# A change to a kernel

A Trainium2 kernel in raw Bass. Each change is traced through the code before it is run; then its result is given, and at the end why.

## The inputs

From the reference program:

~~~python
D_MODEL = 1024
BATCH = 1
SEQ = 512
DEPTH = 1
CHUNK = 64
MIX_WIDTH = D_MODEL
CONV_W = MIX_WIDTH // 2
LRU_W = MIX_WIDTH - CONV_W
N_CONV_HEADS = 8
N_LRU_HEADS = 8
CONV_HD = CONV_W // N_CONV_HEADS
LRU_HD = LRU_W // N_LRU_HEADS
SHORT_CONV_K = 3
LRU_CONV_K = 4
LRU_C = 8.0
N_IN = 3 * CONV_W + 2 * LRU_W
PEER_HEADS = 8
PEER_TOPK = 16
N_KEYS = 128
N_EXPERTS = N_KEYS * N_KEYS
PEER_DK = 128
PEER_DK_HALF = PEER_DK // 2
PEER_BLOCK = 128
EPS = 1e-6
Q_BLOCK = 128
A_HEADS = 8
A_HEAD_DIM = 64
A_WIDTH = A_HEADS * A_HEAD_DIM
B_HEADS = 8
B_Q_RANK = 256
B_KV_RANK = 128
B_NOPE = 64
B_ROPE = 32
B_V_DIM = 64
B_WIDTH = B_HEADS * B_V_DIM
ROPE_BASE = 10000.0
FFN_HIDDEN = 2816
NORM_EPS = 1e-6
NEG_INF = -1e30
IN_SIZES = (A_WIDTH, A_WIDTH, A_WIDTH, A_HEADS, B_Q_RANK, B_KV_RANK, B_ROPE, D_MODEL, D_MODEL)
IN_WIDTH = 3 * A_WIDTH + A_HEADS + B_Q_RANK + B_KV_RANK + B_ROPE + 2 * D_MODEL
_drawn_inputs = setup_inputs
def setup_inputs(seed=0):
    out = dict(first_inputs(seed))
    for name, value in second_inputs(seed + 1).items():
        if name != "x":
            out[name + "_2"] = value
    return out
def setup_inputs(seed=0):
    import zlib
    import numpy as np
    out = dict(_drawn_inputs(seed))
    spreads = {}
    factors = {'norm1_g': 4.772,
     'conv_b_b': 2.77,
     'b_r': 8.0,
     'b_i': 8.0,
     'gn_a': 8.0,
     'gn_b': 8.0,
     'norm2_g': 6.252,
     'norm_mix_g_2': 3.368,
     'q_a_norm_g_2': 8.0,
     'kv_a_norm_g_2': 8.0,
     'b_gate_2': 8.0,
     'norm_ffn_g_2': 6.956}
    for name, (base, spread) in spreads.items():
        noise = np.random.default_rng([zlib.crc32(name.encode()), seed]).standard_normal(out[name].shape)
        drawn = base * np.exp(spread * noise) if base else spread * noise
        out[name] = __import__('jax').numpy.asarray(drawn.astype(out[name].dtype))
    for name, factor in factors.items():
        out[name] = (out[name] * factor).astype(out[name].dtype)
    return out
~~~

## The kernel

This version passes the check below. Parts that the changes do not touch are left out, as marked.

~~~python
import math
from contextlib import ExitStack
import numpy as np
import concourse.bass as bass
from concourse import mybir
F32 = mybir.dt.float32
F32R = mybir.dt.float32r
I32 = mybir.dt.int32
U32 = mybir.dt.uint32
ALU = mybir.AluOpType
ACT = mybir.ActivationFunctionType
AX_X = mybir.AxisListType.X
P = 128
T = 512
D = 1024
KD = D // P
TB = T // P
# ... lines 18 to 20 left out
HEADS = 8
# ... lines 22 to 24 left out
N_KEYS = 128
# ... lines 26 to 68 left out
def two_pi_parts(scale, bits, n):
    rest, parts = 2 * math.pi * scale, []
# ... lines 71 to 79 left out
    def inc(self, key):
        self.count += self.step
        if self.counting:
            assert key not in self.values, key
            self.values[key] = self.count
        assert self.values[key] == self.count, key
        return self.sem, self.step
# ... lines 87 to 96 left out
        self.tensors, self.order, self.at = tensors, [], {}
    def take(self, key):
        self.at[key] = len(self.order) % len(self.tensors)
# ... lines 100 to 139 left out
def build(nc, a, out_cols, values, counting):
    with ExitStack() as ctx:
        def sb(name, shape, dt=F32, scope=ctx):
            return scope.enter_context(nc.sbuf_tensor(name, shape, dt))
# ... lines 144 to 162 left out
        zeros_stored = [signal(f"zeros{tb}_stored", 16) for tb in range(SCATTERED)]
# ... lines 164 to 169 left out
        x_put_aside = [signal(f"x{k}_put_aside", 16) for k in range(KD)]
        x_returned = [signal(f"x{k}_returned", 16) for k in range(KD)]
        gate_stored = [signal(f"gate{i}_stored", 16) for i in range(4)]
# ... lines 173 to 177 left out
        q_rot_landed = [signal(f"q_rot{i}_landed", 16) for i in range(2)]
        k_twice = [signal(f"k_twice{i}_landed", 16) for i in range(2)]
        out_stored = signal("out_stored", 16)
        banks = Banks([ctx.enter_context(nc.psum_tensor(f"bank{i}", [P, T], F32)) for i in range(N_BANKS)])
        stat_bank = ctx.enter_context(nc.psum_tensor("bank_stat", [P, T], F32))
        columns = sb("columns", [P, N_COLUMNS])
        consts = sb("consts", [P, N_CONSTS])
        scope = ExitStack()
# ... lines 186 to 191 stand in the diff
        scope = ExitStack()
        latent_kv_hi = sb("latent_kv_hi", [P, T], F32R, scope)
        latent_kv_lo = sb("latent_kv_lo", [P, T], F32R, scope)
        scope.close()
        v_b_lo = sb("v_b_lo", [P, TB, 512], F32R)
        ada = sb("ada", [P, 48])
        gain2 = sb("gain2", [P, KD])
        ada_sum = sb("ada_sum", [P, 48])
# ... lines 200 to 204 left out
        zeros = sb("zeros", [P, P])
        gain_mix = sb("gain_mix", [P, KD])
        gate_bias = sb("gate_bias", [P, 16])
        table = sb("rotation_table", [P, T])
# ... lines 209 to 211 left out
        scope = ExitStack()
# ... lines 213 to 238 left out
        scope.close()
        scope = ExitStack()
        hidden = [sb(f"hidden{i}", [P, GROUP, T], F32, scope) for i in range(2)]
        route = ExitStack()
# ... lines 243 to 265 left out
        keys = stage[1][:].rearrange("p g j t -> p (g j t)")[:, 0:HEADS * N_KEYS].rearrange("p (h n) -> p h n", h=HEADS)
        route.close()
# ... lines 268 to 273 left out
        scope.close()
# ... lines 275 to 280 left out
        att = ExitStack()
        h_scale = sb("h_scale", [P, T], F32, att)
        ident_r = sb("ident_r", [P, P], F32R, att)
        causal_r = sb("causal_r", [P, P], F32R, att)
        pick_r = sb("pick_r", [P, HEADS], F32R, att)
        bias_r = sb("key_bias", [P, T], F32R, att)
        stats = sb("att_stats", [P, 64, 3], F32, att)
        k_rot = sb("k_rot", [P, T], F32R, att)
        cosine = sb("cosine", [P, T], F32, att)
        scope = ExitStack()
        v_a_hi = sb("v_a_hi", [P, TB, 512], F32R, scope)
# ... lines 292 to 307 stand in the diff
        small = sb("small", [P, T], F32, early)
        qk = sb("qk", [P, 2, T], F32, early)
        k_turned = sb("k_turned", [P, 2, T], F32, early)
        forget_rows = sb("forget", [P, 5, T], F32, early)
        early.close()
        prob_hi = [sb(f"prob_hi{i}", [P, 13, P], F32R, scope) for i in range(2)]
        prob_lo = [sb(f"prob_lo{i}", [P, 13, P], F32R, scope) for i in range(2)]
        early = ExitStack()
        k_mask = sb("k_mask", [TB, T], F32, early)
        early.close()
        early = ExitStack()
        rot_hi = sb("rot_hi", [P, 2, T], F32R, early)
# ... lines 320 to 330 stand in the diff
        att.close()
        forget = forget_rows[0:HEADS]
        latent_hi = [latent_q_hi[:, 0, :], latent_q_hi[:, 1, :], latent_kv_hi[:]]
# ... lines 334 to 342 stand in the diff
        scope = ExitStack()
        f_hi = sb("ffn_hi", [P, FFN_TILES, T], F32R, scope)
        f_lo = sb("ffn_lo", [P, FFN_TILES, T], F32R, scope)
        silu = sb("silu", [P, 2, T], F32, scope)
        ffn_scale = sb("ffn_scale", [P, T], F32, scope)
        scope.close()
        def const(name):
# ... lines 350 to 366 left out
        ADA_AT = {column: j for j, column in enumerate(ADA_ORDER) if column is not None}
        ADA_BEFORE = {j: max([i for i in range(j) if ADA_ORDER[i] is not None], default=None) for j in range(48)}
# ... lines 369 to 376 left out
        def beside_u(g):
            return KEPT <= g < N_GROUPS - 1
        STEPS = HEADS * TB // 2 + 3
        GATE_AT = [{2 * n: [(n, 0)] for n in range(8)}, {}]
        for n in range(8):
            GATE_AT[0][2 * n + 1] = [(n, 1)]
        for n in range(9, 16):
# ... lines 384 to 392 stand in the diff
            return slice(64 * (h % 2), 64 * (h % 2) + 64)
        def lo_rows(h):
            return hi_rows(h + 1)
        UNITS = [(kind, h, i) for kind in (0, 1) for h in range(HEADS) for i in range(TB)]
        block_over = {}
        ROUTED_AT = [[None] * HEADS + list(range(ROUTE_STEPS - HEADS))]
        for tb in range(1, TB):
# ... lines 400 to 415 left out
        def tensor():
            M = nc.tensor
            def take(key):
                bank = banks.take(key)
                before = banks.before(key)
                for done in (act, dve):
                    if before in done:
                        M.wait_ge(*done[before])
                return bank
            def partial(key, bank, n, m_hi, m_lo, tiles, start, stop, ready=None):
                hi, lo = w_hi[n % SPLIT], w_lo[n % SPLIT]
                M.wait_ge(*hi_done[n])
                for i, (c, k) in enumerate(tiles):
                    if ready:
                        for done in ready(k):
                            M.wait_ge(*done)
# ... lines 432 to 456 left out
            def spread(key, at, expanded_values=None):
                bank = take(key)
                for tb in range(TB):
                    r = rms[:, at + tb:at + tb + 1].broadcast_to([P, P]) if expanded_values is None \
# ... lines 461 to 500 left out
            for k in range(KD):
                for done in ready(k):
                    M.wait_ge(*done)
# ... lines 504 to 564 left out
            for h in range(HEADS + 1):
                if h < HEADS:
                    product(("q", h), BLOCK_AT["w_q", h], h_hi_tiles, h_lo_tiles, h_ready("h2") if h == 0 else None)
                if h:
                    M.wait_ge(*act["q", h - 1])
                    if h == 1:
                        M.wait_ge(*keys_landed["keys"])
                    for c in range(2):
                        bank = take(("score", h - 1, c))
                        for tb in range(TB):
                            ins = M.matmul(bank[:, tb * N_KEYS:(tb + 1) * N_KEYS],
                                           q_tile[64 * c:64 * c + 64, (h - 1) % 2, tb * P:(tb + 1) * P],
                                           keys[64 * c:64 * c + 64, h - 1, :], start=True, stop=True)
# ... lines 578 to 611 left out
            product(("latent", 0), BLOCK_AT["w_latent2", 0], h_hi_tiles, h_lo_tiles)
# ... lines 613 to 619 left out
            product(("latent", 1), BLOCK_AT["w_latent2", 1], h_hi_tiles, h_lo_tiles)
            M.wait_ge(*dve["x2_both"])
            spread("h_scale", 8)
            product(("latent", 2), BLOCK_AT["w_latent2", 2], h_hi_tiles, h_lo_tiles)
# ... lines 624 to 630 left out
            def queries(n):
                names = [("q_nope", p) for p in range(4)] if n == 0 else [("q_rope", 0), ("q_swap", 0), ("q_rope", 1), ("q_swap", 1)]
                b = BLOCK_AT["w_q_up", n]
                M.wait_ge(*hi_done[b])
                M.wait_ge(*lo_done(b))
                for key in names:
                    take(key)
                    at = key[1] if n == 0 else key[1] + (2 if key[0] == "q_swap" else 0)
                    for k in range(2):
                        ins = latent_product(key, b, k * 512 + at * P, k, k, k == 0, k == 1)
                    ins.then_inc(*pe.inc(key))
                block_over[b] = names[-1]
            for n in range(8):
                if n == 6:
                    M.wait_ge(*act["latent_hi", 1])
                    M.wait_ge(*dve["latent_lo", 1])
                    queries(1)
# ... lines 648 to 658 left out
            for n in range(4):
# ... lines 660 to 662 left out
                for kk in range(2):
                    k = 2 * n + kk
                    for tb, bank in enumerate(taken):
                        w = slice(kk * 512, kk * 512 + 512)
                        t = slice(tb * P, tb * P + P)
# ... lines 668 to 671 left out
            def keys_and_values(part):
                b = BLOCK_AT["w_kv_up", 0]
                M.wait_ge(*hi_done[b])
                M.wait_ge(*lo_done(b))
                if part == 0:
                    for p in range(HEADS // 2):
                        take(("kb", p))
                        latent_product(("kb", p), b, p * P, 0, 2, True, True).then_inc(*pe.inc(("kb", p)))
                else:
                    for tb in range(TB):
                        bank = take(("vb", tb))
                        t = slice(tb * P, tb * P + P)
                        three(bank[:], latent_kv_hi[:, t], latent_kv_lo[:, t], w_hi[b % SPLIT][:, 512:], w_lo[b % SPLIT][:, 512:],
                              True, True).then_inc(*pe.inc(("vb", tb)))
                    block_over[b] = ("vb", TB - 1)
            def gate_part(n, half):
# ... lines 688 to 696 left out
                    M.matmul(stat_bank[:], hi[:, k * P:(k + 1) * P], h_lo[:, k, :], start=k == 0, stop=False)
                    M.matmul(stat_bank[:], hi[:, k * P:(k + 1) * P], h_hi[:, k, :], start=False, stop=False)
                if half == 1:
                    M.wait_ge(*lo_done(b))
                    for k in range(KD):
                        ins = M.matmul(stat_bank[:], lo[:, k * P:(k + 1) * P], h_hi[:, k, :], start=False, stop=k == KD - 1)
                    ins.then_inc(*pe.inc(("gates", n)))
# ... lines 704 to 713 stand in the diff
                if u == HEADS * TB:
                    M.wait_ge(*dve["k_rot_lo"])
                if kind == 1 and i == 0:
                    M.wait_ge(*dve["kb", p])
                    M.wait_ge(*dve["q_nope", p])
                    M.wait_ge(*q_rot_landed[h // 4][h // 4])
# ... lines 720 to 728 stand in the diff
                        ins = M.matmul(bank[:, n - P:n], ident_r[:], causal_r[:], start=False, stop=True)
                    else:
                        ins = M.matmul(bank[:, 0:n], q_rot(h)[0:MASKED, q], k_rot[0:MASKED, 0:n], start=False, stop=True)
                    ins.then_inc(*pe.inc(("att", u + e)))
            def turn(u):
                kind, h, i = UNITS[u]
                bank = take(("att_turn", u))
# ... lines 736 to 739 left out
            def att_values(head_no):
# ... lines 741 to 746 left out
                pair = slice((h // 2) * P, (h // 2) * P + P)
                for kb in range(TB):
                    blocks = slice(4 * kb, 3 * kb + TB)
# ... lines 750 to 763 left out
            for kind in range(2):
                for step in range(STEPS):
# ... lines 766 to 768 left out
                    if kind == 0 and step == STEPS - 3:
                        keys_and_values(0)
# ... lines 771 to 773 left out
                    if kind == 1 and step == STEPS - 3:
                        spread("final", 0)
                    if kind == 1 and STEPS - 3 <= step < STEPS - 1:
                        branch("branch_a", step - (STEPS - 3), 0)
                    if step < STEPS - 3:
                        score(s)
                    if 2 <= step < STEPS - 1:
# ... lines 781 to 791 stand in the diff
                branch("branch_b", k, 8)
            for k in range(KD):
                product(("out2", k), BLOCK_AT["w_out2", k], tiles_of(merged_hi), tiles_of(merged_lo),
                        (lambda n: [act["merged_hi", n], dve["merged_lo", n]]) if k == 0 else None)
            for f in range(FFN_TILES):
                product(("ffn_gate", f), BLOCK_AT["w_ffn_gate", f], h_hi_tiles, h_lo_tiles, h_ready("h4") if f == 0 else None)
                if f == 0:
# ... lines 799 to 821 left out
        def scalar():
# ... lines 823 to 835 left out
            def root(key, at, n, width):
                S.activation(rms[:, at:at + n], stat_bank[:, at:at + n], ACT.Sqrt, bias=col("eps"),
                             scale=1.0 / width).then_inc(*act.inc(key))
# ... lines 839 to 892 left out
            for c in range(4):
                S.activation(u_fac[:, c, :], r_gate[:, c, :], ACT.Tanh, scale=decay[:, c:c + 1]).then_inc(*act.inc(("tanh", c)))
                S.wait_ge(*act["tanh", c])
                S.activation(r_gate[:, c, :], r_gate[:, c, :], ACT.Exp, scale=minus_decay[:, c:c + 1]) \
# ... lines 897 to 919 left out
            def head_expand(tiles):
                for c in tiles:
# ... lines 922 to 930 left out
                    S.activation(expanded[c % 2][:].rearrange("p (n d) -> p n d", d=HEAD_DIM),
                                 rms[:, at:at + 8].unsqueeze(2).broadcast_to([P, 8, HEAD_DIM]), ACT.Copy) \
# ... lines 933 to 1046 left out
            for i, g in enumerate(MIX_ORDER):
# ... lines 1048 to 1051 left out
                for k in range(KD):
# ... lines 1053 to 1055 left out
                    if i == len(MIX_ORDER) - 2 and k == KD - 1:
                        S.wait_ge(*dve["angle"])
                        S.activation(table[:], table[:], ACT.Sin).then_inc(*act.inc("sine"))
                    if i == len(MIX_ORDER) - 1:
# ... lines 1060 to 1062 left out
                        S.activation(h_hi[:, k, :], x[:, k, :], ACT.Copy, scale=gain_mix[:, k:k + 1]) \
                            .then_inc(*act.inc(("h3_hi", k)))
                        for s in range(2):
# ... lines 1066 to 1068 left out
                            S.activation(scaled[:, s, :] if first else square[:, s, :], x[:, k, :], ACT.Square,
                                         scale=col("final", k) if s else 1.0).then_inc(*act.inc(("x2_square", s, k)))
# ... lines 1071 to 1077 left out
            S.activation(r_new, r_new, ACT.Sqrt, bias=col("eps"), scale=1.0 / D).then_inc(*act.inc("x2_new"))
# ... lines 1079 to 1082 left out
            for t in range(2):
                S.wait_ge(*dve["latent", t])
                S.activation(square[:, t, :], latent[:, t, :], ACT.Square).then_inc(*act.inc(("latent_square", t)))
            def hi_of_latent(n):
                S.wait_ge(*dve["latent_scaled", n])
                if n == 2:
                    for k in range(4, KD):
                        S.wait_ge(*x_put_aside[k][k])
                S.activation(latent_hi[n], temporary(n % 2), ACT.Identity, bias=0.0).then_inc(*act.inc(("latent_hi", n)))
            def copy(key, dst, src, wait, scale=1.0):
                S.wait_ge(*wait)
                S.activation(dst, src, ACT.Copy, scale=scale).then_inc(*act.inc(key))
            for n in range(8):
                split_hi(BLOCK_AT["w_qk2", n] + 3)
                if n == 0:
                    S.wait_ge(*pe["q_sum"])
                    root("q_root", 12, TB, 2 * P)
                    S.wait_ge(*dve["latent", 2])
                    S.activation(square[:, 0, :], latent[:, 2, :], ACT.Square).then_inc(*act.inc(("latent_square", 2)))
# ... lines 1102 to 1108 left out
                for e in range(2):
                    h = 2 * (n % 4) + e
                    copy(("qk_hi", n) if e else ("qk_hi_even", n), (query if n < 4 else key_hi)[hi_rows(h), h, :],
                         qk[hi_rows(h), n % 2, :], dve["qk", n], ATT_SCALE_A if n < 4 else 1.0)
                if n >= 6:
                    copy(("rot_hi", n - 6), rot_hi[:, n - 6, :], turned_queries[n - 6][:, 0, :], dve["turned", n - 6], ATT_SCALE_B)
# ... lines 1115 to 1125 left out
                split_hi(BLOCK_AT["w_v2", n] + 3)
            copy("bias_hi", bias_r[0:HEADS, :], forget[:, 4, :], dve["key_bias"])
            for tb in range(TB):
                copy(("va", tb), v_a_hi[:, tb, :], banks["va", tb][:],
                     pe["va_block", 3], r_both[:, tb:tb + 1])
            split_hi(BLOCK_AT["w_gates2", 1] + 1)
            def keys_hi(pairs):
                for p in pairs:
# ... lines 1134 to 1141 stand in the diff
                for p in range(4):
                    for h in (2 * p, 2 * p + 1):
                        copy(("q_nope", p) if h % 2 else ("q_nope_even", p), query[hi_rows(h), h, :], banks["q_nope", p][hi_rows(h), :],
                             pe["q_nope", p], ATT_SCALE_B)
            def gate_2(n):
                S.wait_ge(*dve["gates", n])
                S.activation(gate_tile(n), gate_tile(n), ACT.Tanh, bias=gate_bias[:, n:n + 1], scale=0.5).then_inc(*act.inc(("gate_2", n)))
            def exponent(u):
# ... lines 1150 to 1154 left out
                S.activation(prob[u % 4][:, 0:n], banks["att", u][:, 0:n], ACT.Exp, bias=stats[:, u, 0:1],
                             accum_out=stats[:, u, 1:2]).then_inc(*act.inc(("att", u)))
# ... lines 1157 to 1162 left out
            def att_copy(head_no):
                kind, h = divmod(head_no, HEADS)
                r, tile = hi_rows(h), 4 * kind + h // 2
                if head_no == 0:
                    S.wait_ge(*rot_stored["masks"])
                if head_no < 14:
                    copy(("att_values", head_no), att_whole[tile][r, :], banks["att_values", head_no][r, :], pe["att_values", head_no])
                else:
                    copy(("att_hi", head_no), att_hi[r, tile, :], banks["att_values", head_no][r, :], pe["att_values", head_no])
            def att_tiles_hi(tiles):
                for tile in tiles:
                    copy(("att_hi_tile", tile), att_hi[:, tile, :], att_whole[tile], pe["gates", 15])
            for kind in range(2):
                for step in range(STEPS):
# ... lines 1177 to 1195 left out
                            split_hi(BLOCK_AT["w_gates2", n + 1] + 1)
                        elif n == 7:
                            split_hi(BLOCK_AT["w_kv_up", 0] + 1)
                        elif n == 15:
                            split_hi(BLOCK_AT["w_branch_a", 0] + 1)
                        else:
                            split_hi(BLOCK_AT["w_gates2", n + 1] + 1)
                    if kind == 0 and step == STEPS - 3:
# ... lines 1204 to 1210 stand in the diff
                    if kind == 1 and step == STEPS - 3:
                        S.wait_ge(*dve["gates", 15])
                        copy("final", final_rstd[:], banks["final"][:], pe["final"])
# ... lines 1214 to 1220 stand in the diff
                split_hi(BLOCK_AT["w_branch_b", m2] + 3)
                for n in range(2):
                    k = 2 * m2 + n
                    S.wait_ge(*dve["merged", k])
                    S.activation(merged_hi[:, k, :], merged[:, k, :], ACT.Copy, scale=0.5).then_inc(*act.inc(("merged_hi", k)))
            for k in range(KD):
                split_hi(BLOCK_AT["w_out2", k] + 3)
                S.wait_ge(*dve["x3", k])
                S.activation(h_hi[:, k, :], x[:, k, :], ACT.Copy, scale=col("norm_ffn", k)).then_inc(*act.inc(("h4_hi", k)))
# ... lines 1230 to 1252 left out
        def vector():
# ... lines 1254 to 1279 left out
            def ada_tile(j):
                V.wait_ge(*ada_landed[ada_slot(j)][j])
                if ADA_BEFORE[j] is not None:
                    V.wait_ge(*dve["ada", ADA_BEFORE[j]])
                V.tensor_tensor_reduce(out=ada_scratch[:], in0=ada_raw[ada_slot(j)], in1=c_act[:], scale=1.0, scalar=0.0,
# ... lines 1285 to 1294 left out
            def low(key, dst, tmp, hi, shift=None):
                if shift is None:
# ... lines 1297 to 1444 left out
            def add_to_x(k, product, key, gate=None, done=None):
                V.wait_ge(*pe[done or product])
                if gate is None:
# ... lines 1448 to 1476 left out
            def lockstep(*chains):
# ... lines 1478 to 1485 left out
                for done in before:
                    V.wait_ge(*done)
            def top16(src, value, at, removed):
                return [lambda: V.max(value[:, 0:8], src),
                        lambda: V.max_index(at[:, 0:8], value[:, 0:8], src),
                        lambda: V.match_replace(src, value[:, 0:8], src, removed),
                        lambda: V.max(value[:, 8:16], src),
                        lambda: V.max_index(at[:, 8:16], value[:, 8:16], src)]
            def sums_of(dst, h):
                return lambda: V.tensor_tensor(dst, top_s[:, h, 0, :].unsqueeze(2).broadcast_to([P, TOPK, TOPK]),
                                               top_s[:, h, 1, :].unsqueeze(1).broadcast_to([P, TOPK, TOPK]), ALU.add)
            top_f = top_s
            def route_tokens(tb):
# ... lines 1499 to 1513 left out
                for c in range(2):
                    for q in range(2):
                        hs = slice(4 * q, 4 * q + 4)
                        chain(V.tensor_tensor(sums16[:].rearrange("p h a b -> p (h a) b"),
                                              half_f[:, c, hs, :].rearrange("p h s -> p (h s)").unsqueeze(2)
                                              .broadcast_to([P, 4 * TOPK, TOPK]),
                                              const("iota16").unsqueeze(1).broadcast_to([P, 4 * TOPK, TOPK]), ALU.is_equal))
                        chain(V.tensor_tensor(sums16[:], sums16[:], top_f[:, hs, c, :].unsqueeze(2)
                                              .broadcast_to([P, 4, TOPK, TOPK]), ALU.mult))
# ... lines 1523 to 1526 left out
                V.tensor_tensor(w, best[:], best[:, :, 0:1].broadcast_to([P, HEADS, TOPK]), ALU.subtract) \
# ... lines 1528 to 1544 left out
                chain(V.tensor_tensor(w_out, w, total[:, 1, :].unsqueeze(2).broadcast_to([P, HEADS, TOPK]), ALU.mult), ("routed", tb))
                yield
            def make_hot(tb, quad):
# ... lines 1548 to 1556 left out
                V.tensor_tensor(hot[:], placed[:, 0, t0:t0 + 4].unsqueeze(2).broadcast_to([P, 4, P]),
                                const("iota").unsqueeze(1).broadcast_to([P, 4, P]), ALU.is_equal) \
# ... lines 1559 to 1608 left out
            def table_steps():
                V.wait_ge(*position_landed["position"])
                yield chain(V.tensor_copy(table[:], position[:]))
                yield chain(V.tensor_scalar(table[:], table[:], col("inv_freq"), None, ALU.mult))
                rounder = 1.5 * 2.0 ** 23
                for scale, parts in ((256.0, two_pi_parts(256.0, 10, 5)), (1.0, two_pi_parts(1.0, 14, 2))):
                    yield chain(V.tensor_scalar(turns[:], table[:], 1.0 / (2 * math.pi * scale), rounder, ALU.mult, ALU.add))
                    yield chain(V.tensor_scalar(turns[:], turns[:], -rounder, None, ALU.add))
                    for part in parts:
                        yield chain(V.scalar_tensor_tensor(table[:], turns[:], -part, table[:], ALU.mult, ALU.add))
                yield chain(V.tensor_scalar(table[:], table[:], col("phase"), None, ALU.add))
                yield chain(V.tensor_scalar(turns[:], table[:], math.pi, -2 * math.pi, ALU.is_gt, ALU.mult))
                yield chain(V.tensor_tensor(table[:], table[:], turns[:], ALU.add))
                yield chain(V.tensor_scalar(table[:], table[:], 3.1415925, -3.1415925, ALU.min, ALU.max), "angle")
# ... lines 1623 to 1640 left out
            chain(V.tensor_scalar(table[:], table[:], col("sign"), None, ALU.mult), "table")
# ... lines 1642 to 1664 left out
            for t in range(3):
                scaled_product(latent[:, t, :], ("latent", t))
                dve.also(("latent", t), ("latent", t))
# ... lines 1668 to 1671 left out
            V.tensor_tensor(k_turned[64:96, 0, :], small[64:96, :], table[64:96, :], ALU.mult).then_inc(*dve.inc("k_cosine"))
            V.tensor_tensor(k_turned[64:96, 1, :], small[96:128, :], table[96:128, :], ALU.mult).then_inc(*dve.inc("k_sine"))
# ... lines 1674 to 1679 left out
            def latent_scaled(t, spread):
                if t == 2:
                    V.wait_ge(*dve["latent_lo", 0])
                V.scalar_tensor_tensor(temporary(t % 2), latent[:, t, :], col("q_norm", t) if t < 2 else col("kv_norm"),
                                       banks[spread][:], ALU.mult, ALU.mult).then_inc(*dve.inc(("latent_scaled", t)))
            def latent_lo_part(t):
                V.wait_ge(*act["latent_hi", t])
                low(("latent_lo", t), latent_lo[t], temporary(t % 2), latent_hi[t])
            def low_of_scaled(key, dst, src, scale, hi, wait):
                V.wait_ge(*wait)
                V.scalar_tensor_tensor(dst, src, scale, hi.bitcast(F32), ALU.mult, ALU.subtract).then_inc(*dve.inc(key))
# ... lines 1691 to 1697 stand in the diff
                lows_of_heads(("qk_lo", n), n % 4, qk[:, n % 2, :], ATT_SCALE_A if n < 4 else 1.0, act["qk_hi", n], n >= 4)
            def rot_low(j):
                low_of_scaled(("rot_lo", j), rot_lo[:, j, :], turned_queries[j][:, 0, :], ATT_SCALE_B, rot_hi[:, j, :], act["rot_hi", j])
            for n in range(8):
                split_lo(BLOCK_AT["w_qk2", n] + 2)
# ... lines 1703 to 1708 stand in the diff
                        V.wait_ge(*pe["q_swap", j])
                        V.tensor_tensor(turned[:, 1, :], banks["q_swap", j][:], table[:], ALU.mult).then_inc(*dve.inc(("q_swap", j)))
                        V.wait_ge(*dve["q_swap", j])
                        V.tensor_tensor(turned[:, 0, :], turned[:, 0, :], turned[:, 1, :], ALU.add).then_inc(*dve.inc(("turned", j)))
                if n >= 2:
                    V.wait_ge(*dve["qk_lo", n - 2])
                scaled_product(qk[:, n % 2, :], ("qk", n))
                if n:
# ... lines 1717 to 1738 left out
            V.wait_ge(*act["k_rot_hi"])
            low("k_rot_lo", k_rot[64:96, :], k_turned[0:32, 0, :], k_rot[0:32, :])
            for n in range(4):
                split_lo(BLOCK_AT["w_v2", n] + 2)
                for _ in range(4):
                    next(forgetting, None)
            for _ in forgetting:
# ... lines 1746 to 1753 stand in the diff
            split_lo(BLOCK_AT["w_gates2", 0] + 1)
            def keys_lo(pairs):
                for p in pairs:
                    lows_of_heads(("kb", p), p, banks["kb", p], 1.0, act["kb", p], True)
            def values_lo():
                V.wait_ge(*pe["vb", TB - 1])
                for tb in range(TB):
                    V.wait_ge(*act["vb", tb])
                    low(("vb", tb), v_b_lo[:, tb, :], banks["vb", tb][:], v_b_hi[:, tb, :])
            def queries_lo():
# ... lines 1764 to 1772 stand in the diff
                n = (UNITS[u][2] + 1) * P
                V.wait_ge(*pe["att", u])
                V.tensor_reduce(stats[:, u, 0:1], banks["att", u][:, 0:n], AX_X, ALU.max, negate=True) \
                    .then_inc(*dve.inc(("att_max", u)))
            def reciprocal(u):
                V.wait_ge(*act["att", u])
                V.reciprocal(stats[:, u, 2:3], stats[:, u, 1:2]).then_inc(*dve.inc(("att_sum", u)))
# ... lines 1780 to 1785 left out
            def att_low(head_no):
                r, tile = hi_rows(head_no), 4 + head_no % HEADS // 2
# ... lines 1788 to 1790 left out
            def att_tiles_lo(tiles):
                for tile in tiles:
                    V.wait_ge(*act["att_hi_tile", tile])
                    low(("att_lo_tile", tile), att_lo[:, tile, :], att_whole[tile], att_hi[:, tile, :])
# ... lines 1795 to 1799 left out
            for kind in range(2):
                for step in range(STEPS):
# ... lines 1802 to 1810 left out
                    if kind == 0 and step == STEPS - 3:
                        keys_lo((0, 1))
# ... lines 1813 to 1815 left out
                    if kind == 0 and step == STEPS - 3:
                        keys_lo((2, 3))
# ... lines 1818 to 1821 left out
                    for n, half in GATE_AT[kind].get(step, ()):
                        if half == 0:
                            split_lo((BLOCK_AT["w_kv_up", 0] if n == 7 else BLOCK_AT["w_branch_a", 0] if n == 15 else
                                      BLOCK_AT["w_gates2", n + 1]) + 1)
                        elif n == 7:
                            split_lo(BLOCK_AT["w_gates2", 8] + 1)
                    if kind == 0 and step == STEPS - 3:
# ... lines 1829 to 1842 stand in the diff
                    k = 2 * m2 + n
                    if k:
                        branch_a_out(k)
            def merged_low(k):
                V.wait_ge(*act["merged_hi", k])
                V.scalar_tensor_tensor(merged_lo[:, k, :], merged[:, k, :], 0.5, merged_hi[:, k, :].bitcast(F32),
                                       ALU.mult, ALU.subtract).then_inc(*dve.inc(("merged_lo", k)))
# ... lines 1850 to 1887 left out
            for m in range(KD):
                split_lo(BLOCK_AT["w_ffn_down", m, 2] + 2)
                add_to_x(m, ("down", m), ("x4", m), done=("down", m, 2))
# ... lines 1891 to 1895 left out
        def gpsimd():
            G = nc.gpsimd
            split = [0]
            def split_lo(limit):
                while split[0] < min(limit, len(PLAN)):
                    n = split[0]
                    if n in POOL_LOW:
                        w = block_width(n)
                        G.wait_ge(*hi_done[n])
                        G.tensor_tensor(w_lo[n % SPLIT][:, 0:w], w_raw[n % RAW][:, 0:w], w_hi[n % SPLIT][:, 0:w].bitcast(F32),
                                        ALU.subtract).then_inc(*lo_pool.inc(n))
                    split[0] += 1
            def x_adds(name, k, ready):
                if k == 1:
                    G.wait_ge(*act[name + "_square", 0])
                if 1 < k < KD - 1:
                    G.wait_ge(*pool[name + "_added", k - 1])
                if 0 < k < KD - 1:
                    G.wait_ge(*ready)
                    G.tensor_tensor(scaled[:, 0, :], scaled[:, 0, :], square[:, k % 2, :], ALU.add) \
                        .then_inc(*pool.inc((name + "_added", k)))
            G.memset(zeros[:], 0.0).then_inc(*pool.inc("zeros"))
            split_lo(1)
            G.memset(padded[:, :, 0:3], 0.0).then_inc(*pool.inc("pad"))
            for i in range(8):
                split_lo(i + 2)
            G.memset(conv_pad[:, :, 0:2], 0.0).then_inc(*pool.inc("conv_pad"))
            for i in range(8, 18):
                split_lo(i + 2)
            def head_lo(c):
                G.wait_ge(*act["y_hi", c])
                G.tensor_tensor(y_lo[c], temporary(c), y_hi[c].bitcast(F32), ALU.subtract).then_inc(*pool.inc(("y_lo", c)))
# ... lines 1928 to 1940 left out
            for tb in range(SCATTERED):
                G.wait_ge(*zeros_stored[tb][N_GROUPS - 1])
                G.wait_ge(*dve["routed", tb])
                for h in range(HEADS):
                    if h:
                        G.wait_ge(*scattered[tb, h - 1, TOPK - 1])
                    for n in range(TOPK):
                        c = h * TOPK + n
                        G.indirect_dma_start(out=coef_store[:], out_offset=bass.IndirectOffsetOnAxis(ap=place_at[:, tb, c:c + 1], axis=0),
                                             in_=share[:, tb, c:c + 1], in_offset=None, compute_op=ALU.add) \
                            .then_inc(*scattered.inc((tb, h, n)))
            G.wait_ge(*scattered[SCATTERED - 1, HEADS - 1, TOPK - 1])
            G.wait_ge(*stage_stored[0][T // TOK - 2])
            G.wait_ge(*stage_stored[1][T // TOK - 1])
            def load_group(i):
                if i < len(MIX_ORDER):
                    g = MIX_ORDER[i]
                    if i >= 2:
                        G.wait_ge(*dve["mix_lo", MIX_ORDER[i - 2], GROUP - 1])
                    G.dma_start(weight[g % 2][:].rearrange("p s j t -> p (s j t)"),
                                coefs[g].rearrange("p s j t -> p (s j t)")).then_inc(*weight_landed[g % 2].inc(g))
                    if g < KEPT:
                        G.wait_ge(*hidden_stored[g % 2][g, HALF])
                        G.dma_start(hidden[g % 2][:], hidden_store[g]).then_inc(*hidden_landed[g % 2].inc(g))
            load_group(0)
            load_group(1)
            G.dma_start(position[:], a["positions"]).then_inc(*position_landed.inc("position"))
            for i in range(2, len(MIX_ORDER)):
                load_group(i)
            last = MIX_ORDER[-1]
            for k in range(KD - 1):
                for s in range(2):
                    if k:
                        G.wait_ge(*act["x2_square", s, k])
                        if k > 1:
                            G.wait_ge(*pool["x2_added", s, k - 1])
# ... lines 1977 to 1982 stand in the diff
                G.wait_ge(*dve["att_sum", u])
                G.tensor_scalar(p, p, stats[:, u, 2:3], None, ALU.mult).then_inc(*pool.inc(("att_prob", u)))
            for m2 in range(4):
                split_lo(BLOCK_AT["w_branch_a", m2] + 2)
            for m2 in range(4):
                split_lo(BLOCK_AT["w_branch_b", m2] + 2)
            for k in range(KD):
                x_adds("x3", k, act["x3_square", k])
            for f in range(FFN_TILES):
                G.wait_ge(*act["silu", f])
                if f == 0:
                    G.wait_ge(*act["ffn_scale"])
                G.tensor_tensor(silu[:, f % 2, :], silu[:, f % 2, :], ffn_scale[:], ALU.mult).then_inc(*pool.inc(("silu", f)))
            for m in range(KD):
                x_adds("x4", m, act["x4_square", m])
        def sync():
# ... lines 1999 to 2015 left out
            def store_zeros():
                if zeroed[0] < SCATTERED * N_GROUPS:
                    tb, g = divmod(zeroed[0], N_GROUPS)
                    Y.dma_start(coefs[g, :, 8 * tb:8 * tb + 8].rearrange("p s j t -> p s (j t)"),
                                zeros[:].unsqueeze(1).broadcast_to([P, P // TOK, P])).then_inc(*zeros_stored[tb].inc(g))
# ... lines 2021 to 2042 left out
            for i in range(8, 20):
                load_weights(i + 5)
                if i == 8:
                    Y.wait_ge(*pool["zeros"])
# ... lines 2047 to 2057 left out
            Y.dma_start(keys, a["keys"]).then_inc(*keys_landed.inc("keys"))
# ... lines 2059 to 2086 left out
            for k in range(KD):
                load_weights(BLOCK_AT["expert_v", last * KD + k] + 5)
                Y.wait_ge(*dve["x2", last, k])
                Y.dma_start(x_store[:, k, :], x[:, k, :]).then_inc(*x_put_aside[k].inc(k))
# ... lines 2091 to 2093 left out
            Y.wait_ge(*dve["table"])
            for n in range(4):
                Y.dma_start(cosine[32 * n:32 * n + 32, :], table[64:96, :]).then_inc(*cosine_landed.inc(n))
# ... lines 2097 to 2099 left out
            Y.dma_start(table[64:96, :], table[96:128, :]).then_inc(*sine_landed.inc("sine"))
            def keys_twice(kind):
                for part in range(2):
                    Y.dma_start(key_hi[lo_rows(part), part::2, :].bitcast(F32), key_hi[hi_rows(part), part::2, :].bitcast(F32)) \
                        .then_inc(*k_twice[part].inc(kind))
            def store_gate(n):
                Y.wait_ge(*act["gate_2", n])
                Y.dma_start(gate_store[:, n, :], gate_tile(n)).then_inc(*gate_stored[n % 4].inc(n))
# ... lines 2108 to 2111 left out
            for n in range(4):
                r = slice(32 * n, 32 * n + 32)
# ... lines 2114 to 2116 left out
            Y.dma_start(rot_store[96:MASKED, :, :], a["mask_rows"][:, 0, :].unsqueeze(1).broadcast_to([TB, HEADS, T])) \
# ... lines 2118 to 2131 left out
            Y.wait_ge(*pe["att", 2 * HEADS * TB - 1])
            for n in range(12, 16):
                Y.wait_ge(*gate_stored[n % 4][n])
# ... lines 2135 to 2155 left out
def constant_matrices():
    r = np.arange(P)
    m = {
# ... lines 2159 to 2161 left out
        "iota": np.broadcast_to(r[None, :], (P, P)),
        "causal": np.where(r[None, :] <= r[:, None], 0.0, NEG),
        "pick": (r[:, None] % 32 == np.arange(HEADS)[None, :]) & (r[:, None] < 64),
        "iota16": np.broadcast_to(np.arange(16)[None, :], (P, 16)),
    }
    return np.concatenate([m[n].astype(np.float32) for n, _ in CONSTS], axis=1)
def lay_out(i):
# ... lines 2169 to 2174 left out
    forget_col = np.zeros((P, 1), f32)
# ... lines 2176 to 2193 left out
    out["c_rows"] = np.broadcast_to(i["c"][0], (P, D))
# ... lines 2195 to 2199 left out
    gates = np.zeros((P, 2, 4, P), f32)
    for g, name in enumerate(("w_r", "w_i")):
        for h in range(HEADS):
            r = slice(64 * (h % 2), 64 * (h % 2) + 64)
            gates[r, g, h // 2, r] = i[name][0, h]
    out["w_lru_gates"] = gates
    out["keys"] = i["sub_keys"][0].transpose(1, 3, 0, 2).reshape(P, HEADS, N_KEYS)
# ... lines 2207 to 2211 left out
    small = np.concatenate([fa, np.zeros((D, 56), f32), kr, kr[:, half:], kr[:, :half]], axis=1)
# ... lines 2213 to 2232 left out
    out["positions"] = np.broadcast_to(i["positions_2"][0], (P, T))
# ... lines 2234 to 2248 left out
~~~

## The check

Each version is built for the chip and then run in the instruction-level simulator with its race detector on. The run must end, and the outputs must be finite and agree with the reference within bounds. A version can fail by a data race, a semaphore race, a deadlock, NaN or inf, wrong values, a read of memory that it has not written, or a refusal by the build. The simulator fills memory that was never written with NaN and refuses most reads of bytes that still belong to an earlier tile. The race detector takes semaphore waits and drains, with what follows from them, as order. Queue order serves between TensorE's matmuls and transposes, except in the row-tile case below; on another engine it does not order a compute instruction's write after an earlier compute instruction's read, whatever the distance. It also counts as data races, when nothing orders them, two engines on one PSUM bank and 32-partition quadrant, reads included; two matmuls from different row tiles of one tiling mode into one bank and quadrant; and two Pool instructions in which different Q7 cores both read or both write the same 16 partitions, the cores being counted from each operand's start partition. A wait on an engine's compute instruction covers its earlier compute instructions. Most reads of SBUF or PSUM bytes last written under another tensor's name are refused, padding included.

## Change 1, to the kernel above

~~~diff
--- before.py
+++ after.py
@@ -186,6 +186,9 @@
         x = sb("residual", [P, KD, T], F32, scope)
         scope.close()
         scope = ExitStack()
+        turned_tiles = sb("turned_queries", [P, 4, T], F32, scope)
+        scope.close()
+        scope = ExitStack()
         v_a_lo = sb("v_a_lo", [P, TB, 512], F32R, scope)
         scope.close()
         q_rot_b = sb("q_rot_b", [P, 4, T], F32R)
@@ -292,16 +295,17 @@
         scope.close()
         q_rot_a = sb("q_rot_a", [P, 4, T], F32R, att)
         scope = ExitStack()
-        gate_tiles = sb("gate_tiles", [P, 4, T], F32, scope)
+        latent_q_hi = sb("latent_q_hi", [P, 2, T], F32R, scope)
+        latent_q_lo = sb("latent_q_lo", [P, 2, T], F32R, scope)
         scope.close()
         v_b_hi = sb("v_b_hi", [P, TB, 512], F32R, att)
         scope = ExitStack()
         query = sb("queries", [P, HEADS, T], F32R, scope)
         key_hi = sb("keys_hi", [P, HEADS, T], F32R, scope)
-        key_lo = sb("keys_lo", [P, 4, T], F32R, scope)
+        key_lo = sb("keys_lo", [P, HEADS, T], F32R, scope)
         scope.close()
         gates = sb("gates", [P, 16, T], F32, att)
-        sb("keys_rest", [P, 4, T], F32, att)
+        keys_rest = sb("keys_rest", [P, HEADS, T], F32, att)
         scope = ExitStack()
         early = ExitStack()
         latent = sb("latent", [P, 3, T], F32, early)
@@ -320,11 +324,6 @@
         rot_lo = sb("rot_lo", [P, 2, T], F32R, early)
         early.close()
         att_a = sb("att_a", [P, 4, T], F32, scope)
-        early = ExitStack()
-        latent_q_hi = sb("latent_q_hi", [P, 2, T], F32R, early)
-        latent_q_lo = sb("latent_q_lo", [P, 2, T], F32R, early)
-        early.close()
-        att_b = sb("att_b", [P, 3, T], F32, scope)
         scope.close()
         merged_hi = sb("merged_hi", [P, KD, T], F32R, att)
         merged_lo = sb("merged_lo", [P, KD, T], F32R, att)
@@ -334,9 +333,9 @@
         latent_lo = [latent_q_lo[:, 0, :], latent_q_lo[:, 1, :], latent_kv_lo[:]]
         r_x, r_new, r_both = rms[:, 0:4], rms[:, 4:8], rms[:, 8:12]
         prob = [square[:, 0, :], square[:, 1, :], scaled[:, 0, :], scaled[:, 1, :]]
-        turned_queries = [gate_tiles[:, 0:2, :], gate_tiles[:, 2:4, :]]
+        turned_queries = [turned_tiles[:, 0:2, :], turned_tiles[:, 2:4, :]]
         att_hi, att_lo = h_hi, h_lo
-        att_whole = [att_a[:, j, :] for j in range(4)] + [att_b[:, j, :] for j in range(3)]
+        att_whole = [att_a[:, j, :] for j in range(4)] + [keys_rest[:, 2 * j, :] for j in range(3)]
         final_rstd = h_scale
         v_hi, v_lo = (v_a_hi, v_b_hi), (v_a_lo, v_b_lo)
         merged = gates
@@ -384,9 +383,7 @@
             GATE_AT[1][2 * n - 17] = [(n, 0)]
             GATE_AT[1][2 * n - 16] = [(n, 1)]
         def gate_tile(n):
-            return gate_tiles[:, n % 4, :] if n < 8 else (table, cosine)[n % 2][:]
-        def gate_tile_free(n):
-            return n - 4 if 4 <= n < 8 else n - 2 if n >= 10 else None
+            return (table, cosine)[n % 2][:]
         def q_rot(h):
             return (q_rot_a, q_rot_b)[h // 4][:, h % 4, :]
         def hi_rows(h):
@@ -704,10 +701,10 @@
                     block_over[b] = ("gates", n)
             def score(u):
                 kind, h, i = UNITS[u]
-                r = slice(64 * (h % 2), 64 * (h % 2) + 64)
                 p = h // 2
                 units = [(take(("att", u + e)), (i + e + 1) * P, slice((i + e) * P, (i + e) * P + P)) for e in range(2)]
                 if u == 0:
+                    M.wait_ge(*pool["keys_zero"])
                     M.wait_ge(*act["constants"])
                     M.wait_ge(*dve["qk_lo", 7])
                     M.wait_ge(*dve["bias_lo"])
@@ -720,9 +717,8 @@
                 if u % (HEADS * TB) == 0:
                     for part in range(2):
                         M.wait_ge(*k_twice[part][kind])
-                for bank, n, q in units:
-                    M.matmul(bank[:, 0:n], query[r, h, q], key_lo[r, p, 0:n], start=True, stop=False)
                 for e, (bank, n, q) in enumerate(units):
+                    M.matmul(bank[:, 0:n], query[:, h, q], key_lo[:, h, 0:n], start=True, stop=False)
                     M.matmul(bank[:, 0:n], query[:, h, q], key_hi[:, h, 0:n], start=False, stop=False)
                     if kind == 0:
                         M.matmul(bank[:, 0:n], pick_r[:, h:h + 1].broadcast_to([P, P]), bias_r[:, 0:n], start=False, stop=False)
@@ -781,11 +777,11 @@
                         turn(s - 4)
                         turn(s - 3)
                     if kind == 0 and step == STEPS - 2:
-                        keys_and_values(1)
+                        queries(0)
                     if step % 2 == 0 and step >= 4:
                         att_values(kind * HEADS + step // 2 - 2)
                 if kind == 0:
-                    queries(0)
+                    keys_and_values(1)
             for k in range(2, KD):
                 branch("branch_a", k, 0)
             for k in range(KD):
@@ -1134,8 +1130,7 @@
                     for h in (2 * p, 2 * p + 1):
                         copy(("kb", p) if h % 2 else ("kb_even", p), key_hi[hi_rows(h), h, :], banks["kb", p][hi_rows(h), :], pe["kb", p])
             def values_hi():
-                for n in range(4, 8):
-                    S.wait_ge(*gate_stored[n % 4][n])
+                S.wait_ge(*pe["q_nope", 3])
                 for tb in range(TB):
                     copy(("vb", tb), v_b_hi[:, tb, :], banks["vb", tb][:], pe["vb", tb])
             def queries_hi():
@@ -1204,7 +1199,7 @@
                         split_hi(BLOCK_AT["w_q_up", 0] + 1)
                     if kind == 0 and step == STEPS - 2:
                         gate_2(8)
-                        values_hi()
+                        queries_hi()
                     if kind == 1 and step == STEPS - 4:
                         att_tiles_hi(range(4))
                         split_hi(BLOCK_AT["w_branch_a", 1] + 1)
@@ -1214,7 +1209,7 @@
                         att_tiles_hi(range(4, 7))
                 if kind == 0:
                     split_hi(BLOCK_AT["w_gates2", 9] + 1)
-                    queries_hi()
+                    values_hi()
             for m2 in range(4):
                 split_hi(BLOCK_AT["w_branch_a", m2] + 3)
             for m2 in range(4):
@@ -1691,7 +1686,7 @@
             def lows_of_heads(key, p, src, scale, wait, keys):
                 V.wait_ge(*wait)
                 for h in (2 * p, 2 * p + 1):
-                    V.scalar_tensor_tensor(key_lo[hi_rows(h), p, :] if keys else query[lo_rows(h), h, :], src[hi_rows(h), :], scale,
+                    V.scalar_tensor_tensor(key_lo[hi_rows(h), h, :] if keys else query[lo_rows(h), h, :], src[hi_rows(h), :], scale,
                                            (key_hi if keys else query)[hi_rows(h), h, :].bitcast(F32), ALU.mult, ALU.subtract) \
                         .then_inc(*dve.inc(key if h % 2 else ("even",) + key))
             def qk_lo(n):
@@ -1703,6 +1698,8 @@
                 if n == 6:
                     V.wait_ge(*cosine_landed[3])
                     V.wait_ge(*sine_landed["sine"])
+                    for k in range(4):
+                        V.wait_ge(*x_put_aside[k][k])
                     for j, turned in enumerate(turned_queries):
                         V.wait_ge(*pe["q_rope", j])
                         V.tensor_tensor(turned[:, 0, :], banks["q_rope", j][:], cosine[:], ALU.mult).then_inc(*dve.inc(("q_rope", j)))
@@ -1746,8 +1743,6 @@
                 pass
             V.wait_ge(*act["bias_hi"])
             low("bias_lo", bias_r[32:32 + HEADS, :], forget[:, 4, :], bias_r[0:HEADS, :])
-            for k in range(4):
-                V.wait_ge(*x_put_aside[k][k])
             for tb in range(TB):
                 low_of_scaled(("va", tb), v_lo[0][:, tb, :], banks["va", tb][:], r_both[:, tb:tb + 1],
                               v_a_hi[:, tb, :], act["va", tb])
@@ -1764,9 +1759,8 @@
                 for p in range(4):
                     lows_of_heads(("q_nope", p), p, banks["q_nope", p], ATT_SCALE_B, act["q_nope", p], False)
             def gate_scaled(n):
-                if gate_tile_free(n) is not None:
-                    done = gate_tile_free(n)
-                    V.wait_ge(*gate_stored[done % 4][done])
+                if n >= 2:
+                    V.wait_ge(*gate_stored[(n - 2) % 4][n - 2])
                 V.wait_ge(*pe["gates", n])
                 V.tensor_tensor(gate_tile(n), stat_bank[:], h_scale[:], ALU.mult).then_inc(*dve.inc(("gates", n)))
             def row_max(u):
@@ -1829,14 +1823,14 @@
                         split_lo(BLOCK_AT["w_q_up", 0] + 1)
                     if kind == 0 and step == STEPS - 2:
                         gate_scaled(8)
-                        values_lo()
+                        queries_lo()
                     if kind == 1 and step == STEPS - 4:
                         att_tiles_lo(range(4))
                     if kind == 1 and step == STEPS - 3:
                         att_tiles_lo(range(4, 7))
                 if kind == 0:
                     split_lo(BLOCK_AT["w_gates2", 9] + 1)
-                    queries_lo()
+                    values_lo()
             for m2 in range(4):
                 split_lo(BLOCK_AT["w_branch_a", m2] + 2)
                 for n in range(2):
@@ -1977,6 +1971,9 @@
                         G.tensor_tensor(scaled[:, s, :], scaled[:, s, :], square[:, s, :], ALU.add) \
                             .then_inc(*pool.inc(("x2_added", s, k)))
             split_lo(BLOCK_AT["w_small2", 0] + 2)
+            G.wait_ge(*pe["latent", 0])
+            G.memset(keys_rest[64:128, 0::2, :], 0.0).then_inc(*pool.inc("even_keys_zero"))
+            G.memset(keys_rest[0:64, 1::2, :], 0.0).then_inc(*pool.inc("keys_zero"))
             split_lo(BLOCK_AT["w_gates2", 0])
             for u, (kind, h, i) in enumerate(UNITS):
                 p = prob[u % 4][:, 0:(i + 1) * P]
~~~

### Trace

1. Hunks in order.
- a. New tile `turned_tiles` [P,4,T] F32 in its own closed scope, between `residual` and `v_a_lo`.
- b. `gate_tiles` removed; `latent_q_hi`, `latent_q_lo` take its scope before `v_b_hi`.
- c. `key_lo` grows from [P,4,T] to [P,8,T], F32R; `keys_rest` grows from 4 to 8 planes, F32, and is now bound to a variable.
- d. Old `latent_q_*` scope and `att_b` removed.
- e. `turned_queries` views `turned_tiles`; `att_whole[4..6]` view `keys_rest[:, 0/2/4, :]`.
- f. `gate_tile(n)` is always `table` or `cosine`; `gate_tile_free` removed.
- g. `score`: wait on `pool["keys_zero"]` at u == 0; the low matmul reads `key_lo[:, h, 0:n]` on 128 partitions.
- h. TensorE: `queries(0)` and `keys_and_values(1)` swap places.
- i. ScalarE: `values_hi` waits `pe["q_nope", 3]`; `queries_hi` and `values_hi` swap.
- j. `lows_of_heads` writes `key_lo[hi_rows(h), h, :]`.
- k. VectorE waits on `x_put_aside[0..3]` move to n == 6.
- l. `gate_scaled` waits `gate_stored` of n-2; `queries_lo` and `values_lo` swap.
- m. GpSimd: wait `pe["latent", 0]`, then two memsets of `keys_rest`.

2. Layout around `key_lo`. One F32 plane of T = 512 is 2 KiB per partition. Closed scopes hand their bytes to the next allocation. Let A be the address after `v_b_hi`.
- Before: `query` A to A+16K, `key_hi` A+16K to A+32K, `key_lo` A+32K to A+40K. After the close, `gates` (16 planes) lies at A to A+32K and the unbound `keys_rest` at A+32K to A+40K, a spacer that holds the bytes of `key_lo`.
- After: `key_lo` A+32K to A+48K, and `keys_rest` A+32K to A+48K. The two tensors cover the same bytes under the names `keys_lo` and `keys_rest`.
- Space: +8 KiB here; inside the following scope `latent_q_*` (8 KiB, closed early) and `att_b` (6 KiB) go. The total cannot be formed from the printed lines.

3. Who writes `key_lo`. The only printed writer is `lows_of_heads` with keys true: `key_lo[hi_rows(h), h, :]`, where `hi_rows(h)` is `slice(64 * (h % 2), 64 * (h % 2) + 64)`.
- p = 0: h = 0 writes partitions 0-63 of plane 0; h = 1 writes 64-127 of plane 1.
- p = 2: h = 4 writes 0-63 of plane 4; h = 5 writes 64-127 of plane 5.
- p = 3: h = 7 writes 64-127 of plane 7.
Half of every plane is never written under `keys_lo`. `keys_twice` duplicates only `key_hi` rows, not `key_lo`.

4. Who writes the other halves. `G.memset(keys_rest[64:128, 0::2, :], 0.0)` covers partitions 64-127 of planes 0, 2, 4, 6, and `G.memset(keys_rest[0:64, 1::2, :], 0.0)` covers 0-63 of planes 1, 3, 5, 7. By step 2 these are exactly the halves left over in step 3. The intent is plain: zeros in `lo_rows(h)` so that the low query rows contribute nothing. The write, however, is made through the tensor named `keys_rest`.

5. The read. At u = 0: kind 0, h = 0, i = 0, e = 0, n = 128. `M.matmul(bank[:, 0:n], query[:, h, q], key_lo[:, h, 0:n], start=True, stop=False)` reads plane 0, partitions 0-127, columns 0-127. The old line read only `key_lo[r, p, 0:n]`, rows that VectorE had written under that name. Do partitions 64-127 now carry the name `keys_lo`? Their last writer is the first memset. The wait on `pool["keys_zero"]` covers both memsets, being the later Pool instruction, so the memset always precedes the read and the bytes always stand under `keys_rest`. The check refuses most reads of bytes last written under another tensor's name. The values would be right, but the read is refused, on every schedule.

6. Is something met earlier? The memsets first.
- They are F32 SBUF writes on GpSimd, legal operands; dim 0 steps one partition.
- Do they overwrite live bytes? A+32K to A+48K belonged to tiles of the earlier phases, whose allocations and last users are in left-out lines. The guard is `G.wait_ge(*pe["latent", 0])` plus the `x2_square` waits before it. Whether these cover every earlier reader is not decidable here.
- Q7 rule: counted from the start partition, the first memset has core 0 on partitions 64-79 up to core 3 on 112-127; the second has core 0 on 0-15 up to core 3 on 48-63. The two touch disjoint partitions, so no conflict between them.
- Neighbours: `split_lo` on Pool writes `w_lo[...]` on all 128 partitions from partition 0, so core 4 writes 64-79, while the first memset writes those partitions from core 0, with no wait on a Pool semaphore between them. This is a candidate race under the Pool rule as worded, on different tensors. It arises only if a block in that range is in `POOL_LOW`, whose definition is left out. The instruction before, the last `x2_added` add, also writes 128 partitions, and `pe["latent", 0]` reaches it only through left-out lines. This stays possible, not shown.

7. `turned_tiles`. Its scope opens where `residual` closed, so it overlays planes 0-3 of `x`, as does `v_a_lo`. The first write at n == 6 now follows `V.wait_ge(*x_put_aside[k][k])` for k = 0..3, which closes the write after the store of `x`. `v_a_lo` is written later by VectorE; the readers are VectorE's adds into `turned[:, 0, :]` and `rot_hi` on ScalarE, both covered by the wait on `act["va", tb]`, and `rot_low` on VectorE. `low_of_scaled(("va", tb))` waits `act["va", tb]`, which follows `bias_hi`, which waits `dve["key_bias"]`; if that follows `rot_low(1)` it is ordered, and that placement is left out.

8. `latent_q_*` now lie under `v_b_hi`. Their last reader is `queries(0)`. `values_hi` waits `pe["q_nope", 3]`, and TensorE issues `queries(0)` before `keys_and_values(1)`. The waits on `gate_stored` 4..7 that left belonged to `gate_tiles`, which is gone. Closed.

9. Gates in `table` and `cosine`. n = 0 writes `table`, n = 1 `cosine`, with no store wait; n = 2 waits `gate_stored[0][0]`, n = 15 waits `gate_stored[1][13]`. The store waits `act["gate_2", n]`, so the reuse is ordered. The first write follows VectorE's reads at n == 6; `pe["gates", 0]` comes after TensorE work that waited on later VectorE results only where left-out lines say so. This lies at or after step 0 of the attention loop.

10. `att_whole[4..6]` in `keys_rest` planes 0, 2, 4: head_no 9 writes partitions 64-127 of plane 0, after the scores of head 0 of kind 1, so later heads keep their zeros. This and any block-order effect of the swap in h come after u = 0.

11. Weighing. The read in step 5 is certain: half of its partitions were last written as `keys_rest` and are read as `keys_lo`. The Pool conflict of step 6 would come earlier, but rests on unseen lines and is only possible. The forecast is a refused read at the first score matmul.

Verdict before the run: it reads memory that it has not written, or goes out of bounds (chance of passing: 7 in 100).

### Result

The version failed with a data race.

~~~text
RaceCondition: Serialization hazard (Pool instruction with Q7 core 0 writing SBUF partitions 64-79 then Pool instruction with Q7 core 4 writing SBUF partitions 64-79): the earlier instruction is Pool instruction #356 and engine Pool is only synchronized with Pool instructions through #355 when the current instruction issues; two Q7 cores both reading, or both writing, the same 16 SBUF partitions at the same time can corrupt data and hang the Pool engine (seen on trn2 hardware). Make the Pool engine wait for the earlier instruction's completion before it issues the current one.
Earlier instruction:
I-22501 :  PL Memset wait:S[tensor_done]>=478 out=[dt.float32@keys_rest_set+262144:[[4096, 64], [1024, 4], [1, 512]]] mode=Const constant=0  update:S[gpsimd_done]++1
Current instruction:
I-22504 :  PL TensorTensor wait:S[weights_hi_done]>=295 out=[dt.float32r@weights_lo0_set:[[1024, 128], [1, 1024]]] in=[dt.float32@weights_raw0_set:[[1024, 128], [1, 1024]], dt.float32@weights_hi0_set:[[1024, 128], [1, 1024]]] op=AluOpType.subtract  update:S[weights_lo_by_gpsimd]++1
~~~

## Trying a fix

Step 6 of the trace found this pair: Pool instruction #356 is the memset `keys_rest[64:128, 0::2, :]`, core 0 on partitions 64-79, and the later TensorTensor is `split_lo`, core 4 there, with Pool synchronized only through #355. Step 5's read under another name still stands behind it.

~~~diff
--- before.py
+++ after.py
@@ -1973,6 +1973,8 @@
             split_lo(BLOCK_AT["w_small2", 0] + 2)
             G.wait_ge(*pe["latent", 0])
-            G.memset(keys_rest[64:128, 0::2, :], 0.0).then_inc(*pool.inc("even_keys_zero"))
-            G.memset(keys_rest[0:64, 1::2, :], 0.0).then_inc(*pool.inc("keys_zero"))
+            for part, key in ((1, "even_keys_zero"), (0, "keys_zero")):
+                nothing = zeros[hi_rows(part), 0:1].unsqueeze(2).broadcast_to([64, HEADS // 2, T])
+                G.tensor_tensor(key_lo[hi_rows(part), 1 - part::2, :], nothing, nothing, ALU.subtract).then_inc(*pool.inc(key))
+            G.wait_ge(*pool["even_keys_zero"])
             split_lo(BLOCK_AT["w_gates2", 0])
             for u, (kind, h, i) in enumerate(UNITS):
~~~

The wait puts the writes from partition 64 before the next `split_lo`; the other half starts at partition 0 and keeps the usual cores. Written as `key_lo`, the zeros can be read by `score`, and the float32r output has the form that `split_lo` already uses. Risks are the double broadcast of `zeros`, the unseen earlier owners of these bytes, and the reordered blocks, which the early stop left untested. Chance of passing: 66 in 100.

The patched version passed the check.

The pass confirms that the wait on `even_keys_zero` orders the half written from partition 64 before the next `split_lo`: a cure. The patched version was not run on a chip. It gives up the overlap of that write with the next Pool subtract and keeps the rest of the change. Writing through `key_lo` also removes step 5's read under another name, but no run shows that refusal or tests that hunk alone.

## Why change 1 failed

The check's rule on Pool cores goes by partitions, whatever the tensors. Before the change, the printed Pool neighbours of this subtract all start at partition 0, so their cores line up without a wait; `hi_done[n]` does not follow the new memset. The message reports corruption and hangs on trn2. The Trainium skill, "GPSIMD Engine Reference", agrees that consecutive Pool instructions are no barrier between cores.

The trace in hindsight. Step 6 named the right pair and cores, then set it aside: "This stays possible, not shown." Step 11 ranked the later read first: "The Pool conflict of step 6 would come earlier, but rests on unseen lines".

`POOL_LOW` is left out, but the trace gave weight to an empty range without testing it. The printed `split_lo(BLOCK_AT["w_gates2", 0])` directly follows the memsets and would be a dead call if no block in its range fell to Pool. One such block makes the race hold on every schedule, well before the first score matmul.

Step 6 also called the `x2_added` add "the instruction before". The call `split_lo(BLOCK_AT["w_small2", 0] + 2)` stands between, and whether it issues a Pool subtract rests on the left-out `POOL_LOW`. Step 5's refusal was never reached, and the patched version no longer contains that read. The byte counts of step 2 hold.

To carry over. When a change adds a Pool instruction whose operand starts at another partition than those of its Pool neighbours, compare the core-to-partition counts with the Pool instructions before and after it. Where two different cores both read or both write the same 16 partitions, look for an order, direct or through another engine, that puts the completion of the earlier instruction before the later one. Rank such a conflict by where it occurs in the program, also when the neighbour comes from a helper call with a condition.
